# A change to a kernel

A Trainium2 kernel in Tile. Each change is traced through the code before it is run; then its result is given, and at the end why.

## The inputs

From the reference program:

~~~python
D_MODEL = 1024
BATCH = 1
SEQ = 512
DEPTH = 2
N_MIXERS = 4
EPS = 1e-6
Q_BLOCK = 128
D_FF = 4 * D_MODEL
DSA_HEADS = 8
DSA_HEAD_DIM = D_MODEL // DSA_HEADS
IDX_HEADS = 8
IDX_DIM = 64
TOPK_MAX = 256
DSA_IN = 3 * D_MODEL + IDX_HEADS * IDX_DIM + IDX_DIM + IDX_HEADS
CONV_WIDTH = 31
MLA_HEADS = 16
MLA_Q_LORA = 384
MLA_KV_LORA = 256
MLA_NOPE = 64
MLA_ROPE = 32
MLA_V = 64
ROPE_THETA = 10000.0
MLA_IN = MLA_Q_LORA + MLA_KV_LORA + MLA_ROPE
GDN_HEADS = 8
GDN_DK = 128
GDN_DV = 128
GDN_CONV = 4
GDN_CHUNK = 64
GDN_HK = GDN_HEADS * GDN_DK
GDN_HV = GDN_HEADS * GDN_DV
GDN_IN = 2 * GDN_HK + 2 * GDN_HV + 2 * GDN_HEADS
_first_inputs = first_inputs
_narrow_inputs = first_inputs
N_EVEN = (DEPTH + 1) // 2
N_ODD = DEPTH // 2
NORM_EPS = 1e-6
RG_WIDTH = D_MODEL
RG_HEADS = 8
RG_HEAD_DIM = RG_WIDTH // RG_HEADS
RG_CONV = 4
RG_C = 8.0
RG_CONV_LEFT = 2
SC_WIDTH = D_MODEL
SC_CONV = 3
SC_CONV_LEFT = 1
EVEN_IN = 2 * RG_WIDTH + 4 * SC_WIDTH
EVEN_MIX = RG_WIDTH + SC_WIDTH
def setup_inputs(seed=0):
    out = dict(first_inputs(seed))
    for name, value in second_inputs(seed + 1).items():
        if name != "x":
            out[name + "_2"] = value
    return out
def setup_inputs(seed=0):
    import zlib
    import numpy as np
    out = dict(_drawn_inputs(seed))
    spreads = {}
    factors = {'even_norm_post_2': 2.693,
     'rg_conv_b_2': 8.0,
     'rg_gate_b_2': 8.0,
     'odd_norm_post_2': 3.616,
     'gla_norm_g_2': 3.165}
    for name, (base, spread) in spreads.items():
        noise = np.random.default_rng([zlib.crc32(name.encode()), seed]).standard_normal(out[name].shape)
        drawn = base * np.exp(spread * noise) if base else spread * noise
        out[name] = __import__('jax').numpy.asarray(drawn.astype(out[name].dtype))
    for name, factor in factors.items():
        out[name] = (out[name] * factor).astype(out[name].dtype)
    return out
~~~

## The kernel

This version passes the check below. Parts that the changes do not touch are left out, as marked.

~~~python
from contextlib import ExitStack
import concourse.bass as bass
import concourse.tile as tile
from concourse import mybir
from concourse._compat import with_exitstack
F32 = mybir.dt.float32
F32R = mybir.dt.float32r
U32 = mybir.dt.uint32
AF = mybir.ActivationFunctionType
ALU = mybir.AluOpType
PSUM = bass.MemoryType.PSUM
P = 128
NT = 512
KD = 8
# ... lines 15 to 19 left out
NF = 80
# ... lines 21 to 38 left out
def tile_model(ctx, tc, xT, wall, gwall, vecs, wglr, wdw, dft, out, taps=None):
# ... lines 40 to 42 left out
    NPAIR = wall.shape[0]
    ctx.enter_context(tc.manual_schedule())
    const = ctx.enter_context(tc.tile_pool(name="const", bufs=1))
    stage = ctx.enter_context(tc.tile_pool(name="stage", bufs=1))
    ring = ctx.enter_context(tc.tile_pool(name="ring", bufs=1))
    big = ctx.enter_context(tc.tile_pool(name="big", bufs=1))
# ... lines 49 to 55 stand in the diff
    st = {"split": 0, "dma": 0, "lo": dve, "own": None, "credit": 0.0, "rot": 0}
    staged, ready, first_half = {}, {}, []
    def dma_to(p):
        while st["dma"] <= min(p, NPAIR - 1):
            j = st["dma"]
            t = stage.tile([P, 2048], F32, tag="stg", name="stg", bufs=PAIRS)
            if j == 0:
                nc.sync.dma_start(t[:, :1024], wall[j][:, :1024])
                first_half.append(t)
# ... lines 65 to 67 left out
            st["dma"] += 1
    def split_to(i):
        while st["split"] <= min(i, 2 * NPAIR - 1):
            c = st["split"]
            dma_to(c // 2 + PAIRS - 1)
            src = staged[c // 2][:, (c % 2) * 1024:(c % 2 + 1) * 1024]
            own = st["own"]
            hi = (own[0] if own else ring).tile([P, 1024], F32R, tag="whi", name="whi", bufs=own[1] if own else R)
            lo = (own[0] if own else ring).tile([P, 1024], F32R, tag="wlo", name="wlo", bufs=own[1] if own else R)
            act.activation(hi, src, AF.Copy)
            eng = st["lo"]
            eng.tensor_tensor(out=lo, in0=src, in1=hi, op=ALU.subtract)
            ready[c] = (hi, lo)
            if c % 2:
                del staged[c // 2]
            st["split"] += 1
    cur = [0]
    def weights(ahead=None):
        i = cur[0]
        cur[0] += 1
        split_to(i + (R - 1 if ahead is None else ahead))
# ... lines 89 to 94 stand in the diff
            g = bg.pop(0)
            try:
                next(g)
                bg.insert(st["rot"] if len(bg) >= st["rot"] else len(bg), g)
            except StopIteration:
                st["credit"] += 1.0
        if not bg:
            st["credit"] = 0.0
    def drain():
        while bg:
            step()
    def mac(o, hi, lo, k, w, xh, xl, first, last, ns=slice(0, NT)):
        pe.matmul(o, lhsT=hi[:, w], rhs=xh[:, k, ns], start=first, stop=False)
        pe.matmul(o, lhsT=hi[:, w], rhs=xl[:, k, ns], start=False, stop=False)
        pe.matmul(o, lhsT=lo[:, w], rhs=xh[:, k, ns], start=False, stop=last)
    def chunk(o, xh, xl, hook=0, wt=None, ks=range(KD)):
        hi, lo = wt or weights()
        for k in ks:
            mac(o, hi, lo, k, slice(k * P, (k + 1) * P), xh, xl, k == 0, k == KD - 1)
            if k % 2 and hook:
                step(hook)
# ... lines 116 to 132 stand in the diff
    nc.sync.dma_start(h[:, 0:2, :], xT[:, 0:2, :])
    dma_to(0)
    for k in range(2, KD, 2):
        nc.sync.dma_start(h[:, k:k + 2, :], xT[:, k:k + 2, :])
    nc.sync.dma_start(first_half[0][:, 1024:], wall[0][:, 1024:])
# ... lines 138 to 145 stand in the diff
    rs = const.tile([P, NT], F32, name="rs")
    rs2 = const.tile([P, NT], F32, name="rs2")
    sacc = const.tile([P, NT], F32, name="sacc")
    sacc2 = const.tile([P, NT], F32, name="sacc2")
    tmp_pool = [None]
    def tmp(name="t"):
        return tmp_pool[0].tile([P, NT], F32, tag="t", name=name, bufs=tmp_pool[1])
    def operand(k, g):
        act.activation(XH[:, k, :], h[:, k, :], AF.Copy, scale=g)
        dve.scalar_tensor_tensor(XL[:, k, :], h[:, k, :], g, XH[:, k, :].bitcast(F32), op0=ALU.mult, op1=ALU.subtract)
    def add_sq(k, src, acc, scale=1.0):
        if k == 0:
            act.activation(acc, src, AF.Square, scale=scale)
        else:
# ... lines 160 to 171 stand in the diff
    def split(dh, dl, src):
        act.activation(dh, src, AF.Copy)
        dve.tensor_tensor(out=dl, in0=src, in1=dh, op=ALU.subtract)
    def tap(name, src):
        if name in taps:
            nc.sync.dma_start(taps[name], src)
    with ExitStack() as d1:
        dp = d1.enter_context(tc.tile_pool(name="dsa", bufs=1))
        tmp_pool[:] = [dp, 5]
        kT = dp.tile([P, 8, NT], F32, name="kT")
        vS = dp.tile([P, 4, 1024], F32, name="vS")
        mb = [dp.tile([P, (j + 1) * P], F32, name=f"mb{j}") for j in range(4)]
        rT = dp.tile([P, 4], F32, name="rT")
        wiT = dp.tile([P, 4, 8], F32, name="wiT")
        kiT = dp.tile([P, NT], F32, name="kiT")
        ones64 = dp.tile([64, 64], F32, name="ones64")
        dve.memset(ones64, 1.0 / 64)
        dve.memset(mb[0], 0.0)
        pool.affine_select(mb[0], mb[0], pattern=[[-1, P]], compare_op=ALU.is_ge, fill=NEG, base=0, channel_multiplier=1)
        for k in range(KD):
            operand(k, V("gmix", k))
# ... lines 193 to 221 stand in the diff
            act.activation(wiT, pt.rearrange("p (j c) -> p j c", j=4)[:, :, 64:72], AF.Copy, scale=8 ** -0.5 * 64 ** -0.5)
            yield
            mu = psum("b", "kimu")
            pe.matmul(mu[0:64], lhsT=ones64, rhs=kw[0:64], start=True, stop=True)
            yield
            d = tmp("kid")
            dve.tensor_tensor(out=d[0:64], in0=kw[0:64], in1=mu[0:64], op=ALU.subtract)
            sq = tmp("kisq")
            act.activation(sq[0:64], d[0:64], AF.Square)
            yield
            va = psum("b", "kivar")
            pe.matmul(va[0:64], lhsT=ones64, rhs=sq[0:64], start=True, stop=True)
            yield
            sd = tmp("kisd")
            act.activation(sd[0:64], va[0:64], AF.Sqrt, bias=eps[0:64])
            ri = tmp("kiri")
            dve.reciprocal(ri[0:64], sd[0:64])
# ... lines 239 to 244 stand in the diff
            for hh in range(8):
                r0 = (hh % 2) * 64
                s = psum("b", "idx")
                pe.matmul(s[:, :w], lhsT=qi[r0:r0 + 64, hh // 2, j * P:(j + 1) * P], rhs=kiT[r0:r0 + 64, :w], start=True, stop=True)
                t = tmp("rl")
# ... lines 250 to 252 left out
                else:
                    dve.scalar_tensor_tensor(score[j], t[:, :w], wiT[:, j, hh:hh + 1], score[j], op0=ALU.mult, op1=ALU.add)
                yield
            pool.affine_select(score[j][:, j * P:], score[j][:, j * P:], pattern=[[-1, P]], compare_op=ALU.is_ge, fill=NEG, base=0, channel_multiplier=1)
            tap(f"score{j}", score[j])
            src = score[j]
            for r in range(TOPK // 8):
                dve.max(m8, src)
                dve.match_replace(work[j], m8, src, GONE)
                src = work[j]
                yield
            dve.tensor_tensor(out=mb[j], in0=work[j], in1=score[j], op=ALU.is_equal)
# ... lines 265 to 278 stand in the diff
            for c in range(4):
                hi, lo = weights()
                for kk in range(2):
                    k = 2 * c + kk
                    wh = hi[:, kk * 512:(kk + 1) * 512]
                    wl = lo[:, kk * 512:(kk + 1) * 512]
                    for t in range(4):
                        xs = slice(t * P, (t + 1) * P)
# ... lines 287 to 293 stand in the diff
        d2.close()
        st["lo"] = dve
        ap = d1.enter_context(tc.tile_pool(name="att", bufs=1))
        OH = ap.tile([P, KD, NT], F32R, name="OH")
        OL = ap.tile([P, KD, NT], F32R, name="OL")
        sc = 128 ** -0.5
        def attend():
# ... lines 301 to 303 left out
            def logits(u):
# ... lines 305 to 308 left out
                lm = tmp("lm")
                mx = ap.tile([P, 1], F32, tag="mx", name="mx", bufs=4)
                dve.tensor_tensor_reduce(lm[:, :w], l[:, :w], mb[j], 1.0, GONE, op0=ALU.add, op1=ALU.max, accum_out=mx)
                nm = ap.tile([P, 1], F32, tag="nm", name="nm", bufs=4)
                dve.tensor_scalar(nm, mx, -sc, None, op0=ALU.mult)
                pr = ap.tile([P, NT], F32, tag="pr", name="pr", bufs=3)
                sm = ap.tile([P, 1], F32, tag="sm", name="sm", bufs=4)
                act.activation(pr[:, :w], lm[:, :w], AF.Exp, scale=sc, bias=nm, accum_out=sm)
                ri = ap.tile([P, 1], F32, tag="ri", name="ri", bufs=4)
# ... lines 318 to 320 left out
                live[u] = (pr, dg)
            def transp(u):
                hd, j = u
                pr, dg = live[u]
                t = psum("b", "pT")
                for s in range(j + 1):
                    pe.matmul(t[:, s * P:(s + 1) * P], lhsT=pr[:, s * P:(s + 1) * P], rhs=dg, start=True, stop=True)
                pt = ap.tile([P, NT], F32, tag="pt", name="pt", bufs=2)
                act.activation(pt[:, :(j + 1) * P], t[:, :(j + 1) * P], AF.Copy)
                live[u] = pt
            def pv(u):
                hd, j = u
                pt = live.pop(u)
                if j == 0:
                    onow[hd] = psum("c", "o")
                o = onow[hd]
                for s in range(j + 1):
                    pe.matmul(o[:, j * P:(j + 1) * P], lhsT=vS[:, s, hd * P:(hd + 1) * P], rhs=pt[:, s * P:(s + 1) * P], start=s == 0, stop=s == j)
# ... lines 339 to 344 stand in the diff
                    yield
                if 0 <= i - 2 < n:
                    transp(units[i - 2])
                if 0 <= i - 4 < n:
# ... lines 349 to 351 left out
        for m in range(8):
            o = psum("mm", "q")
            chunk(o, XH, XL, hook=2 if m else 0)
            q = dp.tile([P, NT], F32, tag="q", name="q", bufs=3)
            dve.tensor_tensor(out=q, in0=o, in1=rs, op=ALU.mult)
            qh[m] = q
# ... lines 358 to 373 stand in the diff
            dve.tensor_tensor(out=h[:, m, :], in0=o, in1=h[:, m, :], op=ALU.add)
            new_h(m, V("gmlp", m))
    tap("h1", h)
    def mlp(nextg, after):
        with ExitStack() as e:
            mp = e.enter_context(tc.tile_pool(name="mlp", bufs=1))
            tmp_pool[:] = [mp, 8]
            UH = mp.tile([P, KD, NT], F32R, name="UH")
            UL = mp.tile([P, KD, NT], F32R, name="UL")
            acc = mp.tile([P, KD, NT], F32, name="acc")
            for g in range(4):
# ... lines 385 to 391 stand in the diff
                    act.activation(r, o, AF.Relu)
                    u = tmp("u")
                    dve.tensor_tensor(out=u, in0=r, in1=r, op=ALU.mult)
                    act.activation(UH[:, m, :], u, AF.Copy)
                    pool.tensor_tensor(out=UL[:, m, :], in0=u, in1=UH[:, m, :], op=ALU.subtract)
                for m in range(8):
                    o = psum("mm", "w2")
                    chunk(o, UH, UL)
                    a = acc[:, m, :]
                    if g == 0:
                        act.activation(a, o, AF.Copy)
                    elif g < 3:
                        dve.tensor_tensor(out=a, in0=o, in1=a, op=ALU.add)
                    else:
                        t = tmp("y")
                        dve.tensor_tensor(out=t, in0=o, in1=a, op=ALU.add)
                        dve.tensor_tensor(out=t, in0=t, in1=rs2, op=ALU.mult)
                        dve.tensor_tensor(out=h[:, m, :], in0=h[:, m, :], in1=t, op=ALU.add)
                        after(m)
    mlp(None, lambda m: new_h(m, V("gmix", 8 + m)))
# ... lines 412 to 418 stand in the diff
        cd = cp.tile([P, NDFT], F32, name="cd")
        wn = cp.tile([TAPS, 1024], F32, name="wn")
        nc.sync.dma_start(cd, dft)
        nc.sync.dma_start(wn, wdw)
        fwd = [[cd[:, (2 * i + j) * NF:(2 * i + j + 1) * NF] for j in range(2)] for i in range(2)]
        fw = [cd[0:TAPS, (4 + i) * NF:(5 + i) * NF] for i in range(2)]
        inv = [cd[0:NF, 6 * NF + i * P:6 * NF + (i + 1) * P] for i in range(2)]
        Wf = [cp.tile([NF, 1024], F32, name=f"Wf{i}") for i in range(2)]
        sS = cp.tile([P, NT], F32, name="sS")
        E1 = cp.tile([P, NT], F32, name="E1")
        dsum = cp.tile([P, NT], F32, name="dsum")
# ... lines 430 to 435 stand in the diff
                    pe.matmul(o[0:NF], lhsT=fw[i], rhs=wn[:, c * 512:(c + 1) * 512], start=True, stop=True)
                    act.activation(Wf[i][:, c * 512:(c + 1) * 512], o[0:NF], AF.Copy)
                    yield
        def centre(m, last=False):
            ym = y[:, m, :]
            dve.tensor_tensor(out=ym, in0=ym, in1=sS, op=ALU.subtract)
            eng = dve if last else pool
            if m == 0:
                act.activation(dsum, ym, AF.Copy)
                act.activation(sacc, ym, AF.Square)
            else:
                eng.tensor_tensor(out=dsum, in0=dsum, in1=ym, op=ALU.add)
                t = tmp("sq")
# ... lines 449 to 458 stand in the diff
            f = [psum("a", "re"), psum("b", "im")]
# ... lines 460 to 485 stand in the diff
                    pool.tensor_tensor(out=sS, in0=y[:, 0, :], in1=y[:, 1, :], op=ALU.add)
                elif m > 1:
                    pool.tensor_tensor(out=sS, in0=sS, in1=y[:, m, :], op=ALU.add)
                if m == 3:
# ... lines 490 to 493 left out
                    act.activation(sS, c, AF.Copy)
                    for q in range(4):
                        centre(q)
                        yield
            else:
                centre(m, m == 7)
            yield
# ... lines 501 to 539 stand in the diff
            act.activation(z, ym, AF.Identity, scale=V("lng", m), bias=V("lnb", m))
            dve.tensor_tensor(out=z, in0=z, in1=sg, op=ALU.mult)
            split(YH[:, m, :], YL[:, m, :], z)
# ... lines 543 to 549 stand in the diff
    def after_last(m):
        operand(m, gfe[:, m:m + 1])
        add_sq(m, h[:, m, :], sacc)
        add_sq(m, h[:, m, :], sacc2, scale=V("gfin", m))
    mlp(None, after_last)
    tap("h4", h)
    with ExitStack() as e:
        ep = e.enter_context(tc.tile_pool(name="even", bufs=1))
        tmp_pool[:] = [ep, 6]
        sz = ep.tile([P, KD, NT], F32, name="sz")
        yb = ep.tile([P, KD, NT], F32, name="yb")
# ... lines 561 to 564 left out
        gp = e2.enter_context(tc.tile_pool(name="rg", bufs=1))
        def softplus_neg():
            lam = V("rlam", 0, 16)
# ... lines 568 to 571 left out
            de = gp.tile([P, 16], F32, name="de")
            dve.tensor_scalar(de, ex, 2.0, None, op0=ALU.add)
            dve.reciprocal(de, de)
            s = gp.tile([P, 16], F32, name="s1")
            dve.tensor_tensor(out=s, in0=ex, in1=de, op=ALU.mult)
            s2 = gp.tile([P, 16], F32, name="s2")
            dve.tensor_tensor(out=s2, in0=s, in1=s, op=ALU.mult)
            pl = gp.tile([P, 16], F32, name="pl")
            dve.memset(pl, 1.0 / 19)
            for n in (17, 15, 13, 11, 9, 7, 5, 3, 1):
                dve.tensor_tensor(out=pl, in0=pl, in1=s2, op=ALU.mult)
                dve.tensor_scalar(pl, pl, 1.0 / n, None, op0=ALU.add)
            dve.tensor_tensor(out=pl, in0=pl, in1=s, op=ALU.mult)
            mn = gp.tile([P, 16], F32, name="mn")
            dve.tensor_scalar(mn, lam, -1.0, 0.0, op0=ALU.mult, op1=ALU.max)
            dve.scalar_tensor_tensor(cx, pl, 2.0, mn, op0=ALU.mult, op1=ALU.add)
# ... lines 588 to 605 stand in the diff
            gw["st"] = t
        def rg(m):
# ... lines 608 to 623 stand in the diff
            for k in range(1, 4):
                dve.scalar_tensor_tensor(u, xa[:, k:k + NT], vec[:, w0 + k:w0 + k + 1], u, op0=ALU.mult, op1=ALU.add)
            yield
            uh = gp.tile([P, NT], F32R, tag="uah", name="uah", bufs=2)
            ul = gp.tile([P, NT], F32R, tag="ual", name="ual", bufs=2)
            split(uh, ul, u)
# ... lines 630 to 635 stand in the diff
                    w = slice(q * P, (q + 1) * P)
                    o = psum("a" if g else "b", "gate")
                    pe.matmul(o, lhsT=wh[:, w], rhs=uh, start=True, stop=False)
                    pe.matmul(o, lhsT=wh[:, w], rhs=ul, start=False, stop=False)
                    pe.matmul(o, lhsT=wl[:, w], rhs=uh, start=False, stop=True)
                    s = gp.tile([P, NT], F32, tag="ri", name="ri", bufs=5)
# ... lines 642 to 647 stand in the diff
            act.activation(sg, sz[:, m, :], AF.Sigmoid)
            pool.tensor_tensor(out=sz[:, m, :], in0=sz[:, m, :], in1=sg, op=ALU.mult)
            th, aa, hs = [], [], []
            for d in range(2):
                t = gp.tile([P, NT], F32, tag="th", name="th", bufs=2)
                act.activation(t, si[d, 0], AF.Tanh, scale=cx[:, 2 * m + d:2 * m + d + 1])
                th.append(t)
                pool.tensor_tensor(out=si[d, 1], in0=si[d, 1], in1=u, op=ALU.mult)
            yield
            for d in range(2):
                a = gp.tile([P, NT], F32, tag="aa", name="aa", bufs=2)
                act.activation(a, si[d, 0], AF.Exp, scale=ncx[:, 2 * m + d:2 * m + d + 1])
                act.activation(si[d, 0], a, AF.Square)
                dve.scalar_tensor_tensor(th[d], si[d, 0], 1.0, th[d], op0=ALU.add, op1=ALU.mult)
                aa.append(a)
            yield
            for d in range(2):
                act.activation(th[d], th[d], AF.Sqrt)
                dve.tensor_tensor(out=th[d], in0=si[d, 1], in1=th[d], op=ALU.mult)
                hh = gp.tile([P, NT], F32, tag="hh", name="hh", bufs=2)
                if d == 0:
                    dve.tensor_tensor_scan(hh, aa[d], th[d], 0.0, op0=ALU.mult, op1=ALU.add)
                else:
                    dve.tensor_tensor_scan(hh[:, ::-1], aa[d][:, ::-1], th[d][:, ::-1], 0.0, op0=ALU.mult, op1=ALU.add)
                hs.append(hh)
                yield
            pool.tensor_tensor(out=hs[0], in0=hs[0], in1=hs[1], op=ALU.add)
            pool.tensor_tensor(out=sz[:, m, :], in0=sz[:, m, :], in1=hs[0], op=ALU.mult)
            yield
        gate_load(0)
        def do_xa(m):
# ... lines 679 to 686 stand in the diff
            dve.tensor_tensor(out=xa[:, 2:NT + 2], in0=o, in1=rs2, op=ALU.mult)
            xas[m] = xa
            bg.append(rg(m))
        def do_za(m):
            o = psum("mm", "za")
            chunk(o, XH, XL, hook=RGH)
            dve.tensor_tensor(out=sz[:, m, :], in0=o, in1=rs2, op=ALU.mult)
            zas.add(m)
        for kind, m in XZ:
            (do_xa if kind == "x" else do_za)(m)
        for m in range(8):
            o = psum("mm", "gc")
            chunk(o, XH, XL, hook=RGH)
            gcs = tmp("gc")
            act.activation(gcs, o, AF.Copy)
            o = psum("mm", "xb")
            chunk(o, XH, XL, hook=RGH)
            pr = tmp("gx")
# ... lines 705 to 727 left out
        drain()
# ... lines 729 to 736 left out
        acc = yb
# ... lines 738 to 753 left out
        oqk = banks8()
        kouter(oqk, XH, XL, each=next_x)
    tap("h5", h)
    with ExitStack() as e:
# ... lines 758 to 760 left out
        gp = e2.enter_context(tc.tile_pool(name="gla", bufs=1))
        vS = gp.tile([P, 4, 1024], F32, name="vS2")
        qk = gp.tile([P, 8, NT], F32, name="qk")
        qkb = gp.tile([P, 8, NT], F32, name="qkb")
        lrT = gp.tile([P, NT], F32, name="lrT")
        rT = gp.tile([P, 4], F32, name="rT2")
        wgl = gp.tile([48, NT], F32, name="wgl")
        nc.sync.dma_start(wgl[0:16], wglr[0])
        nc.sync.dma_start(wgl[32:48], wglr[1])
        rst = gp.tile([P, NT], F32, name="rst")
# ... lines 771 to 774 left out
        for d in range(2):
            mf = gp.tile([P, P], F32, name=f"mf{d}")
            pool.memset(mf, 1.0)
            s = 1 if d == 0 else -1
            pool.affine_select(mf, mf, pattern=[[s, P]], compare_op=ALU.is_ge, fill=0.0, base=0, channel_multiplier=-s)
            mk.append(mf.bitcast(U32)[:, None, :].to_broadcast([P, 4, P]))
# ... lines 781 to 800 stand in the diff
        qs = 128 ** -0.5
        def decay(hd):
            la, ex, C = {}, {}, {}
            for d in range(2):
# ... lines 805 to 807 left out
                b = V("bgl", d * 4 + hd)
                az = tmp("az")
                act.activation(az, z, AF.Abs, bias=b)
                act.activation(az, az, AF.Exp, scale=-1.0)
                t = tmp("la")
                dve.tensor_scalar(t, z, b, 0.0, op0=ALU.add, op1=ALU.min)
                la[d], ex[d] = t, az
                yield
            for d in range(2):
                act.activation(ex[d], ex[d], AF.Ln, bias=1.0)
# ... lines 818 to 836 left out
            for d in (1, 0):
                dst = qkb if d else qk
# ... lines 839 to 845 left out
        def head(hd):
# ... lines 847 to 884 left out
            sq = []
            for eh in range(2):
                o = psum("a", "go")
                ec = slice(hd * 256 + eh * P, hd * 256 + (eh + 1) * P)
                eu = slice(eh * P, (eh + 1) * P)
                for p in range(4):
                    pp = slice(p * P, (p + 1) * P)
# ... lines 892 to 896 left out
                t = tmp("osq")
                act.activation(t, o, AF.Square)
                sq.append(t)
# ... lines 900 to 911 stand in the diff
                m = 2 * hd + eh
                while m not in sr:
                    yield
                pool.tensor_tensor(out=sr[m], in0=on, in1=sr[m], op=ALU.mult)
                done.append(m)
# ... lines 917 to 919 left out
        bg.extend(decay(i) for i in range(4))
        for g in range(2):
            acc = [psum("mm", "v0"), psum("mm", "v1"), psum("a", "v2"), psum("a", "v3")]
            for c in range(4):
                hi, lo = weights()
                for kk in range(2):
                    k = 2 * c + kk
                    wh = hi[:, kk * 512:(kk + 1) * 512]
                    wl = lo[:, kk * 512:(kk + 1) * 512]
# ... lines 929 to 936 left out
        drain()
        bg.extend(head(hd) for hd in range(4))
# ... lines 939 to 956 left out
        for _ in ts:
            pass
        e2.close()
        yp = e.enter_context(tc.tile_pool(name="yout", bufs=1))
        st["own"] = (yp, 8)
        acc = yp.tile([P, KD, NT], F32, name="yacc")
        wts = []
        HN = NT // 2
        for half in range(2):
            hs = slice(half * HN, (half + 1) * HN)
            for m in range(8):
                if half == 0:
                    wts.append(weights())
                hi, lo = wts[m]
                o = psum("mm", "wod")
                for k in range(KD):
                    mac(o[:, :HN], hi, lo, k, slice(k * P, (k + 1) * P), XH, XL, k == 0, k == KD - 1, hs)
                act.activation(acc[:, m, hs], o[:, :HN], AF.Copy, scale=V("opost", m))
                if m == 0:
                    act.activation(sacc[:, hs], o[:, :HN], AF.Square)
                else:
                    t = tmp("sq")
# ... lines 979 to 988 stand in the diff
                eng.tensor_tensor(out=h[:, m, hs], in0=h[:, m, hs], in1=acc[:, m, hs], op=ALU.add)
                if m % 2:
                    nc.sync.dma_start(out[:, m - 1:m + 1, hs], h[:, m - 1:m + 1, hs])
def _dft():
    import numpy as np
    n = 2 * (NF - 1)
    f = np.arange(NF)
# ... lines 996 to 998 left out
    t[:, 0:NF], t[:, NF:2 * NF] = np.cos(own), -np.sin(own)
    before = ang(np.arange(TAPS - 1))
    t[P - TAPS + 1:, 2 * NF:3 * NF], t[P - TAPS + 1:, 3 * NF:4 * NF] = np.cos(before), -np.sin(before)
    taps = ang(TAPS - 1 - np.arange(TAPS))
    t[:TAPS, 4 * NF:5 * NF], t[:TAPS, 5 * NF:6 * NF] = np.cos(taps), -np.sin(taps)
    c = np.where((f == 0) | (f == NF - 1), 1.0, 2.0)[:, None] / n
    t[:NF, 6 * NF:6 * NF + P], t[:NF, 6 * NF + P:] = c * np.cos(own.T), -c * np.sin(own.T)
    return t.astype(np.float32)
def _layout(a):
# ... lines 1008 to 1010 left out
    def cols(w, c0, c1):
# ... lines 1012 to 1087 left out
    gw = f("rg_gate_w_2")[0]
# ... lines 1089 to 1112 left out
~~~

## The check

Each version is built for the chip and then run in the instruction-level simulator with its race detector on. The run must end, and the outputs must be finite and agree with the reference within bounds. A version can fail by a data race, a semaphore race, a deadlock, NaN or inf, wrong values, a read of memory that it has not written, or a refusal by the build. The simulator fills memory that was never written with NaN and refuses most reads of bytes that still belong to an earlier tile. Tile gives a tile its slot at its first write; tiles of one tag take their slots in the order in which the code first writes them, while other ready work may be reordered; a deadlock over slots is found when the kernel is built.

## Change 1, to the kernel above

~~~diff
--- before.py
+++ after.py
@@ -49,7 +49,7 @@
     ps = ctx.enter_context(tc.tile_pool(name="ps", bufs=1, space=PSUM))
     R = 3
     PAIRS = 2
-    RGH, XAB, DCH, HDH = 0.7, 6, 1.0, 2.0
+    RGH, XAB, DCH, HDH, TKH = 0.7, 6, 1.0, 2.0, 1.5
     def psum(tag, name):
         n = {"mm": 3, "a": 2, "b": 2, "c": 1}[tag]
         return ps.tile([P, NT], F32, tag=tag, name=name, bufs=n)
@@ -89,6 +89,13 @@
         return ready.pop(i)
     bg = []
     def step(n=1.0):
+        if n == "all":
+            for g in list(bg):
+                try:
+                    next(g)
+                except StopIteration:
+                    bg.remove(g)
+            return
         st["credit"] += n
         while st["credit"] >= 1.0 and bg:
             st["credit"] -= 1.0
@@ -116,17 +123,30 @@
     def banks8():
         return [psum(t, "ko") for t in ("mm", "mm", "mm", "a", "a", "b", "b", "c")]
     def kouter(outs, xh, xl, each=None):
+        if each:
+            each(0)
+            each(1)
+        last = []
         for k in range(KD):
             hi, lo = weights()
-            if each:
-                each(k)
-            for n in range(8):
-                mac(outs[n], hi, lo, k, slice(n * P, (n + 1) * P), xh, xl, k == 0, k == KD - 1)
+            if each and k + 2 < KD:
+                each(k + 2)
+            if k < KD - 2:
+                for n in range(8):
+                    mac(outs[n], hi, lo, k, slice(n * P, (n + 1) * P), xh, xl, k == 0, False)
+            else:
+                last.append((k, hi, lo))
+        for n in range(8):
+            for k, hi, lo in last:
+                mac(outs[n], hi, lo, k, slice(n * P, (n + 1) * P), xh, xl, False, k == KD - 1)
     vec = const.tile([P, NVEC], F32, name="vec")
     nc.sync.dma_start(vec, vecs)
     def V(name, i=0, n=1):
         o = VEC[name] + i
         return vec[:, o:o + n]
+    warm = const.tile([P, 1], F32, name="warm")
+    dve.memset(warm, 0.0)
+    act.activation(warm, warm, AF.Copy)
     h = big.tile([P, KD, NT], F32, name="h")
     XH = big.tile([P, KD, NT], F32R, name="XH")
     XL = big.tile([P, KD, NT], F32R, name="XL")
@@ -138,8 +158,8 @@
     ident = const.tile([P, P], F32, name="ident")
     dve.memset(ident, 1.0)
     pool.affine_select(ident, ident, pattern=[[-1, P]], compare_op=ALU.is_equal, fill=0.0, base=0, channel_multiplier=1)
-    onesD = const.tile([P, P], F32, name="onesD")
-    dve.memset(onesD, 1.0 / 1024)
+    onesc = const.tile([P, 1], F32, name="onesc")
+    dve.memset(onesc, 1.0 / 1024)
     eps = const.tile([P, 1], F32, name="eps")
     dve.memset(eps, EPS)
     dma_to(PAIRS - 1)
@@ -160,12 +180,32 @@
             t = tmp("sq")
             act.activation(t, src, AF.Square, scale=scale)
             pool.tensor_tensor(out=acc, in0=acc, in1=t, op=ALU.add)
-    def finish_rstd(src_acc, dst, ones=None):
+    def prime(func):
+        act.activation(warm, warm, func)
+    def means(m, acc, col, scale_col):
+        for j in range(4):
+            for a, src in enumerate(acc):
+                pe.matmul(m[:, col + j:col + j + 1], lhsT=src[:, j * P:(j + 1) * P], rhs=scale_col, start=a == 0, stop=a == len(acc) - 1)
+    def spread(dst, cols):
+        b = psum("c", "spread")
+        for j in range(4):
+            pe.matmul(b[:, j * P:(j + 1) * P], lhsT=cols[:, j:j + 1].to_broadcast([P, P]), rhs=ident, start=True, stop=True)
+        act.activation(dst, b, AF.Copy)
+    def small(name):
+        return const.tile([P, 4], F32, tag="small", name=name, bufs=6)
+    def rsqrt_cols(dst, src):
+        s = small("sd")
+        n = src.shape[-1]
+        act.activation(s[:, :n], src, AF.Sqrt, bias=eps)
+        dve.reciprocal(dst, s[:, :n])
+    rc = const.tile([P, 4], F32, name="rc")
+    def finish_rstd(acc, dst, between=None):
         m = psum("c", "mean")
-        pe.matmul(m, lhsT=ones if ones is not None else onesD, rhs=src_acc, start=True, stop=True)
-        s = tmp("sd")
-        act.activation(s, m, AF.Sqrt, bias=eps)
-        dve.reciprocal(dst, s)
+        means(m, [acc], 0, onesc)
+        rsqrt_cols(rc, m[:, 0:4])
+        if between:
+            between()
+        spread(dst, rc)
     def new_h(k, g):
         operand(k, g)
         add_sq(k, h[:, k, :], sacc)
@@ -193,29 +233,28 @@
             if k == 1:
                 split_to(0)
         for k in range(KD):
-            if k == 0:
-                dve.tensor_tensor(out=sacc, in0=h[:, 0, :], in1=h[:, 0, :], op=ALU.mult)
-            else:
-                t = tmp("sq")
-                dve.tensor_tensor(out=t, in0=h[:, k, :], in1=h[:, k, :], op=ALU.mult)
-                pool.tensor_tensor(out=sacc, in0=sacc, in1=t, op=ALU.add)
+            add_sq(k, h[:, k, :], sacc)
         d2 = ExitStack()
         pre = d2.enter_context(tc.tile_pool(name="pre", bufs=1))
         qi = pre.tile([P, 4, NT], F32, name="qi")
         score = [None] + [pre.tile([P, (j + 1) * P], F32, name=f"score{j}") for j in range(1, 4)]
         work = [None] + [pre.tile([P, (j + 1) * P], F32, name=f"work{j}") for j in range(1, 4)]
         m8 = pre.tile([P, 8], F32, name="m8")
-        o = psum("mm", "kiwi")
-        chunk(o, XH, XL)
-        st["lo"] = pool
-        finish_rstd(sacc, rs)
-        kw = tmp("kw")
-        dve.tensor_tensor(out=kw, in0=o, in1=rs, op=ALU.mult)
+        kw = dp.tile([P, NT], F32, name="kw")
+        first = [psum("mm", "kiwi")]
+        chunk(first[0], XH, XL)
+        for m in range(4):
+            first.append(psum("mm" if m < 2 else "a", "qi"))
+            chunk(first[-1], XH, XL)
+            if m == 1:
+                st["lo"] = pool
+                finish_rstd(sacc, rs)
+        dve.tensor_tensor(out=kw, in0=first[0], in1=rs, op=ALU.mult)
+        for m in range(4):
+            dve.tensor_tensor(out=qi[:, m, :], in0=first[1 + m], in1=rs, op=ALU.mult)
         def prep():
-            pt = psum("a", "rsT")
-            for j in range(4):
-                pe.transpose(pt[:, j * P:(j + 1) * P], rs[:, j * P:(j + 1) * P], ident)
-            act.activation(rT, pt.rearrange("p (j c) -> p j c", j=4)[:, :, 0], AF.Copy)
+            yield
+            act.activation(rT, rc, AF.Copy)
             pt = psum("a", "wiT")
             for j in range(4):
                 pe.transpose(pt[:, j * P:(j + 1) * P], kw[:, j * P:(j + 1) * P], ident)
@@ -239,6 +278,9 @@
             dve.tensor_tensor(out=d[0:64], in0=d[0:64], in1=ri[0:64], op=ALU.mult)
             dve.tensor_scalar(kiT[0:64], d[0:64], V("ikg")[0:64], V("ikb")[0:64], op0=ALU.mult, op1=ALU.add)
             nc.sync.dma_start(kiT[64:128], kiT[0:64])
+            yield
+            yield
+            yield
             yield
         def index(j):
             w = (j + 1) * P
@@ -265,14 +307,10 @@
             dve.tensor_scalar(mb[j], mb[j], NEG, None, op0=ALU.mult)
             yield
         bg.append(prep())
-        for m in range(4):
-            o = psum("mm", "qi")
-            chunk(o, XH, XL, hook=1)
-            dve.tensor_tensor(out=qi[:, m, :], in0=o, in1=rs, op=ALU.mult)
         bg.extend(index(j) for j in range(1, 4))
         for m in range(8):
             o = psum("mm", "k")
-            chunk(o, XH, XL, hook=1)
+            chunk(o, XH, XL, hook=TKH)
             dve.tensor_tensor(out=kT[:, m, :], in0=o, in1=rs, op=ALU.mult)
         for g in range(2):
             acc = [psum("mm", "v0"), psum("mm", "v1"), psum("a", "v2"), psum("a", "v3")]
@@ -287,7 +325,7 @@
                         pe.matmul(acc[t], lhsT=XH[:, k, xs], rhs=wh, start=k == 0, stop=False)
                         pe.matmul(acc[t], lhsT=XH[:, k, xs], rhs=wl, start=False, stop=False)
                         pe.matmul(acc[t], lhsT=XL[:, k, xs], rhs=wh, start=False, stop=k == KD - 1)
-                    step(2)
+                    step(2 * TKH)
             for t in range(4):
                 act.activation(vS[:, t, g * 512:(g + 1) * 512], acc[t], AF.Copy, scale=rT[:, t:t + 1])
         drain()
@@ -339,6 +377,8 @@
                 if j == 3:
                     split(OH[:, hd, :], OL[:, hd, :], o)
             n = len(units)
+            yield
+            yield
             for i in range(n + 4):
                 if i < n:
                     logits(units[i])
@@ -358,16 +398,19 @@
             if m == 0:
                 bg.append(attend())
         part = []
-        for i in range(2):
+        for i in range(3):
             o = psum("mm", "wo")
-            wt = weights(1 - i)
+            wt = weights(2 - i)
             chunk(o, OH, OL, hook=2, wt=wt, ks=range(KD - 2))
             part.append((o, wt))
+        for o, wt in part:
+            chunk(o, OH, OL, hook=0, wt=wt, ks=range(KD - 2, KD - 1))
         drain()
         for m in range(8):
-            if m < 2:
+            if m < 3:
                 o, wt = part[m]
-                chunk(o, OH, OL, wt=wt, ks=range(KD - 2, KD))
+                chunk(o, OH, OL, wt=wt, ks=range(KD - 1, KD))
+                split_to(cur[0] + m)
             else:
                 o = psum("mm", "wo")
                 chunk(o, OH, OL)
@@ -385,7 +428,7 @@
                 for m in range(8):
                     o = psum("mm", "w1")
                     chunk(o, XH, XL)
-                    if g == 0 and m == 0:
+                    if g == 0 and m == 4:
                         finish_rstd(sacc, rs)
                         dve.tensor_tensor(out=rs2, in0=rs, in1=rs, op=ALU.mult)
                     r = tmp("relu")
@@ -412,7 +455,7 @@
     tap("h2", h)
     with ExitStack() as e:
         cp = e.enter_context(tc.tile_pool(name="conv", bufs=1))
-        tmp_pool[:] = [cp, 9]
+        tmp_pool[:] = [cp, 6]
         YH = cp.tile([P, KD, NT], F32R, name="YH")
         YL = cp.tile([P, KD, NT], F32R, name="YL")
         y = cp.tile([P, KD, NT], F32, name="y")
@@ -430,6 +473,8 @@
         ones512 = cp.tile([P, P], F32, name="ones512")
         pool.memset(ones512, 1.0 / 512)
         def wfreq():
+            for _ in range(5):
+                yield
             for i in range(2):
                 for c in range(2):
                     o = psum("b", "wf")
@@ -449,10 +494,11 @@
                 act.activation(t, ym, AF.Square)
                 eng.tensor_tensor(out=sacc, in0=sacc, in1=t, op=ALU.add)
         def conv(m, u):
+            yield
             t = psum("b", "uT")
             for b in range(4):
                 pe.transpose(t[:, b * P:(b + 1) * P], u[:, b * P:(b + 1) * P], ident)
-            uT = cp.tile([P, NT], F32, tag="uT", name="uT", bufs=2)
+            uT = cp.tile([P, NT], F32, tag="uT", name="uT", bufs=1)
             act.activation(uT, t, AF.Copy)
             yield
             yield
@@ -460,26 +506,26 @@
             for i in range(2):
                 pe.matmul(f[i][0:NF], lhsT=fwd[0][i], rhs=uT, start=True, stop=False)
                 pe.matmul(f[i][0:NF, P:], lhsT=fwd[1][i], rhs=uT[:, :3 * P], start=False, stop=True)
-                yield
+            yield
             pr = {}
             for i in range(2):
                 for j in range(2):
-                    q = tmp("pq")
+                    q = cp.tile([NF, NT], F32, tag="pq", name="pq", bufs=6)
                     w = Wf[j][:, m * P:(m + 1) * P][:, None, :].to_broadcast([NF, 4, P])
-                    dve.tensor_tensor(out=q[0:NF].rearrange("p (b c) -> p b c", b=4), in0=f[i][0:NF].rearrange("p (b c) -> p b c", b=4), in1=w, op=ALU.mult)
+                    dve.tensor_tensor(out=q.rearrange("p (b c) -> p b c", b=4), in0=f[i][0:NF].rearrange("p (b c) -> p b c", b=4), in1=w, op=ALU.mult)
                     pr[i, j] = q
-            dve.tensor_tensor(out=pr[0, 0][0:NF], in0=pr[0, 0][0:NF], in1=pr[1, 1][0:NF], op=ALU.subtract)
-            dve.tensor_tensor(out=pr[0, 1][0:NF], in0=pr[0, 1][0:NF], in1=pr[1, 0][0:NF], op=ALU.add)
+            dve.tensor_tensor(out=pr[0, 0], in0=pr[0, 0], in1=pr[1, 1], op=ALU.subtract)
+            dve.tensor_tensor(out=pr[0, 1], in0=pr[0, 1], in1=pr[1, 0], op=ALU.add)
+            yield
             yield
             yield
             yield
             o = psum("a", "cv")
             for b in range(4):
                 bb = slice(b * P, (b + 1) * P)
-                pe.matmul(o[:, bb], lhsT=pr[0, 0][0:NF, bb], rhs=inv[0], start=True, stop=False)
-                pe.matmul(o[:, bb], lhsT=pr[0, 1][0:NF, bb], rhs=inv[1], start=False, stop=True)
+                pe.matmul(o[:, bb], lhsT=pr[0, 0][:, bb], rhs=inv[0], start=True, stop=False)
+                pe.matmul(o[:, bb], lhsT=pr[0, 1][:, bb], rhs=inv[1], start=False, stop=True)
             act.activation(y[:, m, :], o, AF.Identity, bias=V("bdw", m))
-            tap(f"cy{m}", y[:, m, :])
             yield
             if m < 4:
                 if m == 1:
@@ -501,39 +547,41 @@
         bg.append(wfreq())
         for m in range(8):
             o = psum("mm", "a2")
-            chunk(o, XH, XL, hook=1)
+            chunk(o, XH, XL, hook="all")
             if m == 0:
                 finish_rstd(sacc, rs)
             t2 = tmp("t2")
             dve.tensor_tensor(out=t2, in0=o, in1=rs, op=ALU.mult)
             sg = tmp("sg")
             act.activation(sg, t2, AF.Sigmoid, bias=V("bpw1", 8 + m))
+            if m == 7:
+                prime(AF.Sqrt)
             o = psum("mm", "a1")
-            chunk(o, XH, XL, hook=1.5)
+            chunk(o, XH, XL, hook="all")
             t1 = tmp("t1")
             dve.tensor_tensor(out=t1, in0=o, in1=rs, op=ALU.mult)
             u = cp.tile([P, NT], F32, tag="u", name="u", bufs=2)
             dve.scalar_tensor_tensor(u, t1, V("bpw1", m), sg, op0=ALU.add, op1=ALU.mult)
             bg.append(conv(m, u))
-        drain()
-        c1 = psum("c", "lnm")
-        pe.matmul(c1, lhsT=onesD, rhs=dsum, start=True, stop=True)
-        c2 = psum("b", "lnv")
-        pe.matmul(c2, lhsT=onesD, rhs=sacc, start=True, stop=True)
-        act.activation(E1, c1, AF.Copy)
-        t = tmp("e1s")
-        act.activation(t, c1, AF.Square)
-        s = tmp("sd")
-        dve.tensor_tensor(out=s, in0=c2, in1=t, op=ALU.subtract)
-        act.activation(s, s, AF.Sqrt, bias=eps)
-        dve.reciprocal(rs, s)
-        for m in range(8):
-            ym = y[:, m, :]
-            dve.tensor_tensor(out=ym, in0=ym, in1=E1, op=ALU.subtract)
+        while bg:
+            step("all")
+        c1 = psum("b", "lnm")
+        means(c1, [dsum], 0, onesc)
+        means(c1, [sacc], 4, onesc)
+        e1, v = small("e1"), small("v")
+        act.activation(e1, c1[:, 0:4], AF.Copy)
+        dve.tensor_tensor(out=v, in0=e1, in1=e1, op=ALU.mult)
+        dve.tensor_tensor(out=v, in0=c1[:, 4:8], in1=v, op=ALU.subtract)
+        rsqrt_cols(rc, v)
+        prime(AF.Sigmoid)
+        dve.tensor_tensor(out=e1, in0=e1, in1=rc, op=ALU.mult)
+        spread(rs, rc)
+        spread(E1, e1)
         outs = banks8()
         def lnorm(m):
             ym = y[:, m, :]
             dve.tensor_tensor(out=ym, in0=ym, in1=rs, op=ALU.mult)
+            dve.tensor_tensor(out=ym, in0=ym, in1=E1, op=ALU.subtract)
             z = tmp("z")
             sg = tmp("sg")
             act.activation(sg, ym, AF.Sigmoid, scale=V("lng", m), bias=V("lnb", m))
@@ -543,7 +591,9 @@
         kouter(outs, YH, YL, each=lnorm)
         for m in range(8):
             dve.scalar_tensor_tensor(h[:, m, :], outs[m], V("bpw2", m), h[:, m, :], op0=ALU.add, op1=ALU.add)
-            new_h(m, V("gmlp", 8 + m))
+            operand(m, V("gmlp", 8 + m))
+        for m in range(8):
+            add_sq(m, h[:, m, :], sacc)
     tap("h3", h)
     gfe = const.tile([P, 8], F32, name="gfe")
     dve.tensor_tensor(out=gfe, in0=V("gfin", 0, 8), in1=V("epre", 0, 8), op=ALU.mult)
@@ -588,18 +638,26 @@
             dve.tensor_scalar(cx, cx, 8.0, None, op0=ALU.mult)
             dve.tensor_scalar(ncx, cx, -1.0, None, op0=ALU.mult)
         def comb_scale():
-            finish_rstd(sacc, rs)
-            m = psum("c", "mean2")
-            pe.matmul(m, lhsT=onesD, rhs=sacc2, start=True, stop=True)
-            t = tmp("b")
-            dve.tensor_tensor(out=t, in0=rs, in1=rs, op=ALU.mult)
-            dve.tensor_tensor(out=t, in0=m, in1=t, op=ALU.mult)
-            s = tmp("sd")
-            act.activation(s, t, AF.Sqrt, bias=eps)
-            dve.reciprocal(rs2, s)
-            dve.tensor_tensor(out=rs2, in0=rs2, in1=rs, op=ALU.mult)
+            m = psum("c", "mean")
+            means(m, [sacc], 0, onesc)
+            means(m, [sacc2], 4, onesc)
+            rsqrt_cols(rc, m[:, 0:4])
+            t, r2 = small("t"), small("r2")
+            dve.tensor_tensor(out=t, in0=rc, in1=rc, op=ALU.mult)
+            dve.tensor_tensor(out=t, in0=m[:, 4:8], in1=t, op=ALU.mult)
+            rsqrt_cols(r2, t)
+            dve.tensor_tensor(out=r2, in0=r2, in1=rc, op=ALU.mult)
+            spread(rs2, r2)
+            spread(rs, rc)
             pool.tensor_tensor(out=rq, in0=rs2, in1=rs2, op=ALU.mult)
         xas, zas, gw = {}, set(), {}
+        def gate_split():
+            t = gw.pop("st")
+            wh = gp.tile([P, 1024], F32R, tag="gwh", name="gwh", bufs=1)
+            wl = gp.tile([P, 1024], F32R, tag="gwl", name="gwl", bufs=1)
+            act.activation(wh, t, AF.Copy)
+            pool.tensor_tensor(out=wl, in0=t, in1=wh, op=ALU.subtract)
+            gw["w"] = (wh, wl)
         def gate_load(g):
             t = gp.tile([P, 1024], F32, tag="gst", name="gst", bufs=1)
             nc.sync.dma_start(t, gwall[g])
@@ -608,16 +666,6 @@
             while m not in xas:
                 yield
             xa = xas.pop(m)
-            if m % 2 == 0:
-                t = gw.pop("st")
-                wh = gp.tile([P, 1024], F32R, tag="gwh", name="gwh", bufs=1)
-                wl = gp.tile([P, 1024], F32R, tag="gwl", name="gwl", bufs=1)
-                act.activation(wh, t, AF.Copy)
-                pool.tensor_tensor(out=wl, in0=t, in1=wh, op=ALU.subtract)
-                gw["w"] = (wh, wl)
-                if m < 6:
-                    gate_load(m // 2 + 1)
-            wh, wl = gw["w"]
             u = gp.tile([P, NT], F32, tag="ua", name="ua", bufs=2)
             w0 = VEC["rcw"] + m * 4
             dve.tensor_scalar(u, xa[:, 0:NT], vec[:, w0:w0 + 1], V("rcb", m), op0=ALU.mult, op1=ALU.add)
@@ -630,6 +678,7 @@
             yield
             yield
             si = {}
+            wh, wl = gw["w"]
             for d in range(2):
                 for g in range(2):
                     q = (m % 2) * 4 + d * 2 + g
@@ -642,6 +691,10 @@
                     act.activation(s, o, AF.Sigmoid, bias=V("rgb", m * 4 + d * 2 + g))
                     si[d, g] = s
                     yield
+            if m % 2 and m < 7:
+                gate_split()
+                if m < 5:
+                    gate_load(m // 2 + 2)
             while m not in zas:
                 yield
             sg = tmp("sg")
@@ -679,8 +732,17 @@
             o = psum("mm", "xa")
             chunk(o, XH, XL, hook=RGH)
             if m == 0:
+                xaw.append(o)
+                return
+            if m == 1:
                 comb_scale()
                 softplus_neg()
+                put_xa(0, xaw[0])
+                gate_split()
+                gate_load(1)
+            put_xa(m, o)
+        xaw = []
+        def put_xa(m, o):
             xa = gp.tile([P, NT + 3], F32, tag="xa", name="xa", bufs=XAB)
             pool.memset(xa[:, 0:2], 0.0)
             pool.memset(xa[:, NT + 2:], 0.0)
@@ -781,20 +843,19 @@
             t = gp.tile([P, 4, P], F32, name=f"Sm{d}")
             pool.memset(t, 0.0)
             Sm.append(t)
-        ones256 = gp.tile([P, P], F32, name="ones256")
+        ones256 = gp.tile([P, 1], F32, name="ones256")
         pool.memset(ones256, 1.0 / 256)
-        act.activation(qk[:, 7, :], oqk[7], AF.Copy)
-        finish_rstd(sacc, rs)
-        for m in (3, 4, 5, 6, 0, 1, 2):
-            dve.tensor_tensor(out=qk[:, m, :], in0=oqk[m], in1=rs, op=ALU.mult)
-        pool.tensor_tensor(out=qk[:, 7, :], in0=qk[:, 7, :], in1=rs, op=ALU.mult)
+        for m in (0, 1, 7):
+            act.activation(qk[:, m, :], oqk[m], AF.Copy)
         o = psum("mm", "lr")
         chunk(o, XH, XL)
+        finish_rstd(sacc, rs)
+        act.activation(rT, rc, AF.Copy)
         dve.tensor_tensor(out=lrT, in0=o, in1=rs, op=ALU.mult)
-        pt = psum("a", "rsT2")
-        for j in range(4):
-            pe.transpose(pt[:, j * P:(j + 1) * P], rs[:, j * P:(j + 1) * P], ident)
-        act.activation(rT, pt.rearrange("p (j c) -> p j c", j=4)[:, :, 0], AF.Copy)
+        for m in range(2, 7):
+            dve.tensor_tensor(out=qk[:, m, :], in0=oqk[m], in1=rs, op=ALU.mult)
+        for m in (0, 1, 7):
+            pool.tensor_tensor(out=qk[:, m, :], in0=qk[:, m, :], in1=rs, op=ALU.mult)
         GA = 1.0 / 16
         E = {}
         gam = {}
@@ -900,12 +961,13 @@
                 os_.append(o)
                 yield
             m = psum("c", "om")
-            for eh in range(2):
-                pe.matmul(m, lhsT=ones256, rhs=sq[eh], start=eh == 0, stop=eh == 1)
-            s = tmp("osd")
-            act.activation(s, m, AF.Sqrt, bias=eps)
+            means(m, sq, 0, ones256)
+            rh = small("rh")
+            rsqrt_cols(rh, m[:, 0:4])
+            yield
             ri = tmp("ori")
-            dve.reciprocal(ri, s)
+            spread(ri, rh)
+            yield
             for eh in range(2):
                 on = tmp("on")
                 dve.scalar_tensor_tensor(on, os_[eh], V("glg", eh), ri, op0=ALU.mult, op1=ALU.mult)
@@ -979,10 +1041,13 @@
                     act.activation(t[:, :HN], o[:, :HN], AF.Square)
                     pool.tensor_tensor(out=sacc[:, hs], in0=sacc[:, hs], in1=t[:, :HN], op=ALU.add)
             mt = psum("c", "mean")
-            pe.matmul(mt[:, :HN], lhsT=onesD, rhs=sacc[:, hs], start=True, stop=True)
-            s = tmp("sd")
-            act.activation(s[:, :HN], mt[:, :HN], AF.Sqrt, bias=eps)
-            dve.reciprocal(rs[:, hs], s[:, :HN])
+            for j in range(2):
+                pe.matmul(mt[:, j:j + 1], lhsT=sacc[:, half * HN + j * P:half * HN + (j + 1) * P], rhs=onesc, start=True, stop=True)
+            rsqrt_cols(rc[:, 0:2], mt[:, 0:2])
+            b = psum("c", "spread")
+            for j in range(2):
+                pe.matmul(b[:, j * P:(j + 1) * P], lhsT=rc[:, j:j + 1].to_broadcast([P, P]), rhs=ident, start=True, stop=True)
+            act.activation(rs[:, hs], b[:, :HN], AF.Copy)
             for m in range(8):
                 eng = pool if m in (3, 6) else dve
                 eng.tensor_tensor(out=acc[:, m, hs], in0=acc[:, m, hs], in1=rs[:, hs], op=ALU.mult)
~~~

### Trace

1. Hunks, in order.
   - `TKH` added; `step` gains an "all" mode.
   - `kouter`: `each` runs two ahead, and chunks 6 and 7 are held to a closing n-loop.
   - `warm` added; `onesD` [P,P] becomes `onesc` [P,1].
   - `means`, `spread`, `small` (6 slots), `rsqrt_cols`, `rc` added; `finish_rstd` rewritten around PSUM tag "c" (1 slot).
   - DSA start: five projections held in mm×3 and a×2; `kw` gets its own tile.
   - `prep`, `attend`: extra yields. `wo`: three partial chunks.
   - mlp: rstd moved to m=4.
   - conv: tag "t" 9 to 6, "uT" 2 to 1, new "pq"×6; layer norm by columns.
   - rg: gate split moved; x0 deferred to x1.
   - gla: q/k evacuation and head norm. End: column rstd per half.

2. `means` arithmetic. `pe.matmul(m[:, col + j:col + j + 1], lhsT=src[:, j * P:(j + 1) * P], rhs=scale_col` gives m[p, j] = sum over k of src[k, 128j+p]/1024, the mean for token 128j+p. Does `start` on a later column spoil an earlier one? The Trainium skill's PSUM page states that first_mm clears the bank's bits and not its data. Every column's group is closed before the next starts, including the two-term `sq` case, where a=0 and a=1 are adjacent. Values survive.

3. `spread` uses lhsT `cols[:, j:j+1].to_broadcast([P, P])` and rhs `ident`: out[p, n] = sum over k of cols[k, j]·ident[k, n] = cols[n, j]. That is the row vector on all partitions, which the old ones-matmul gave. Both operands are fp32 in SBUF and the output is PSUM. The zero step lies in the free dimension and dim 0 still steps one row.

4. Tag "c" has one slot. In `finish_rstd`, `m` is last read by the Sqrt, emitted before `spread` writes its tile. In `comb_scale`, `m[:, 4:8]` is read before the first spread. In conv, "lnm" is in "b" and the two spreads follow each other, each copied out by ACT. In the halves, `mt` is read before `b`. No read of the old tile comes after the new write.

5. DSA start. mm: kiwi, qi0, qi1; a: qi2, qi3; c: mean, then spread. That is 6 of 8 banks. `finish_rstd` needs none of the five held tiles, and the DVE multiplies release them before `prep` writes "wiT" in "a". `rc` is written in `rsqrt_cols` before `act.activation(rT, rc, AF.Copy)`; rc[p, j] has rT's layout. `prep` completes long before the v stage takes both "a" slots: eight k chunks give 8·6 = 48 advances.

6. `wo` weight slots. `weights(2 - i)` asks ahead 2, 1, 0, so the last split is chunk a+2: three held in R=3. After part 0's k=7, `split_to(cur[0] + m)` splits a+3, whose slot is chunk a's, already fully read. m=1 gives a+4 and m=2 gives a+5; m=3 then calls `weights()` for a+3, which asks for a+5. Consistent.

7. Is `OH[:, 6]` written before the k=6 pass, which now precedes `drain()`? Take 32 units, head-major as `if j == 0: onow[hd]` implies, and at most two advances per trip (lines 349 to 351 are left out). Advances 1 and 2 are the new yields; the pv part of trip i is at most advance 4+2i. q chunks m=1..7 give 56 advances and the three partial chunks give 18, 74 in all. Head 6, j=3 is unit 27, pv at i=31, advance 66. Head 5 is unit 23, i=27, advance 58; part 0 reads k=5 after 60. Logits for head m need `qh[m]`: unit 4 runs at advance 11, in chunk m=2, after `qh[1]` is set. All precede their readers.

8. `kouter` slots. Call the chunks 0 to 9 locally. At k=7 `weights()` runs `split_to(i + 2)`, splitting chunk 9 into chunk 6's slot, while chunk 6's `mac` calls are emitted after it. Live: 6, 7, 8 and 9 against 3 slots. Is it a cycle? The write of hi 9 on ACT and of lo 9 wait for PE's closing loop. That loop needs hi/lo 6 and 7, split earlier, and XH/XL rows 6 and 7, emitted by `each(6)` at k=4 and `each(7)` at k=5. It needs nothing from behind the chunk-9 split on ACT, DVE or Pool. PE therefore finishes, the slot frees and chunk 9 follows. Ready matmuls may pass a blocked write, so the build finds a stall rather than a cycle.

9. `kouter` sums. k=0 starts; k=1..5 and 6 accumulate; k=7 has stop. Each `outs[n]` has a whole bank. Order within a bank is k=6 then 7. Correct.

10. mlp. With rstd at m=4, do trips m<4 use `rs`? They use only relu and square; `rs2` is first read at g=3. `sacc` is rewritten only by `after(m)` in g=3. Closed.

11. conv under "all": 8 advances per m. `wfreq` waits 5, then writes its four pieces at advances 6 to 9; conv 0, appended after 8, multiplies by `Wf` at its fifth, advance 13. For one conv: uT is written at 2 and read at 4; the next uT comes 8 later, so one slot suffices. "pq": four are written at 5, two live until 9, and the next four come at 13. `sS` is final near conv 3's tenth advance; conv 4 centres eight later. The sums still arrive in m order.

12. Conv tags in PSUM: "f" (a and b) is written at 4 and read at 5, "cv" (a) is written and copied within one advance, and the next conv's "uT" (b) falls at this conv's tenth. Two slots of each hold. Lines 490 to 493 are left out, so the tag there is not judged.

13. Layer norm: v = E[y²] − e1², rc = 1/sqrt(v+eps), e1·rc spread to E1. `ym*rs - E1` equals (y − mean)·rs. `warm` only sees Copy, Sqrt and Sigmoid of finite values.

14. rg. Group 0 is split and group 1 loaded at x1; rg(1) splits 1 and loads 2; rg(3) splits 2 and loads 3; rg(5) splits 3. Each `gw.pop("st")` has its load. rg(0) and rg(1) enter together, and rg(2) fetches `gw["w"]` after them. Could a z trip read `rs2` before `comb_scale` at x1? `XZ` stands in omitted lines; no printed line shows z before x1.

15. gla: 0, 1 and 7 are copied, freeing two mm banks and "c"; "lr", mean and spread fit there. The Pool multiplies touch only SBUF, `qk` and `rs`. The head norm allocates "om" and "spread" each within one advance. `rh` stays in one of six small slots across one yield.

16. Final halves: lhsT starts at `half * HN + j * P`, two columns, `rs[:, hs]` from 256 columns. Right.

17. Space in conv: tags lose 8 KiB and "pq" adds 12 KiB. The printed pools come to about 99 KiB beside about 98 KiB of stage, ring, big and const, under 208 KiB. DSA gains 2 KiB and stands near 200 KiB.

18. Weighing: no fault follows from the printed lines. The riskiest access is the chunk-9 split into chunk 6's slot in `kouter`. It closes because `mac(outs[n], hi, lo, k, ..., False, k == KD - 1)` depends only on work emitted before that split. The unseen `XZ` order remains. The forecast is a pass.

Verdict before the run: it passes the check (chance of passing: 68 in 100).

### Result

The version passed the check.

## Why change 1 passed

A near version read memory that it had not written, or went out of bounds:

~~~text
RuntimeError: Attempt to read data for sbuf tensor OH_1100 (id: 133) accessed memory that's potentially conflicting with
  - score3_167 (line 240, id: 43)
  - work1_168 (line 241, id: 44)
  - work2_169 (line 241, id: 45)
~~~

From that version to this one:

~~~diff
--- before.py
+++ after.py
@@ -184,6 +184,6 @@
         act.activation(warm, warm, func)
     def means(m, acc, col, scale_col):
-        for a, src in enumerate(acc):
-            for j in range(4):
+        for j in range(4):
+            for a, src in enumerate(acc):
                 pe.matmul(m[:, col + j:col + j + 1], lhsT=src[:, j * P:(j + 1) * P], rhs=scale_col, start=a == 0, stop=a == len(acc) - 1)
     def spread(dst, cols):
@@ -402,6 +402,8 @@
             o = psum("mm", "wo")
             wt = weights(2 - i)
-            chunk(o, OH, OL, hook=2, wt=wt, ks=range(KD - 1))
+            chunk(o, OH, OL, hook=2, wt=wt, ks=range(KD - 2))
             part.append((o, wt))
+        for o, wt in part:
+            chunk(o, OH, OL, hook=0, wt=wt, ks=range(KD - 2, KD - 1))
         drain()
         for m in range(8):
~~~

The weak point is the early `wo` work, which reads `OH` while `attend()` is still writing it one head at a time.

Chunks m=1 to 7 of q advance `attend()` 7·8 = 56 times. Head 6's last `pv` (unit 27, i=31) falls in advance 4+2·31 = 66. Only then does `split(OH[:, hd, :], OL[:, hd, :], o)` fill the whole row.

The near version ran `ks=range(KD - 1)` in one go. Part 0 reached k=6 after hooks at k=1, 3 and 5, so at 56+6 = 62 advances, before 66.

`OH` comes from the "att" pool, opened after `d2.close()`. The bytes therefore still counted as `score3`, `work1` and `work2`, the tiles the message names. The message does not name the reading matmul; part 0's k=6 is the likely one, from the count.

In the passing version `ks=range(KD - 2)` stops at k=5, and `ks=range(KD - 2, KD - 1)` runs after all three parts, at 56+18 = 74. Part 0's k=5 is read at 60, and head 5 is written at 58. k=7 waits for `drain()`.

The deciding rule, no read of bytes still belonging to an earlier tile, is the checker's, shown by the message. The order of reads and writes comes from the code.

On a chip. No chip run of this version is shown, and a pass in the simulator leaves that open.

The trace in hindsight. The forecast was right. Step 7 covers the place of the near failure: its 66 for head 6, 74 for the k=6 pass, and 58 against 60 for head 5 all recount.



Step 7 assumed the head-major unit order and the yields in left-out lines; the message fits that count. Step 14 rested on the unseen `XZ`. Step 8's "Ready matmuls may pass a blocked write" leaned on builder behaviour. The pass settles for this check that the closing loop of `kouter` builds without a slot cycle and that the gate order holds. Step 18 ranked `kouter` riskiest, while the near failure lay in step 7's place.

To carry over. When a consumer loop is moved ahead of the drain of a generator that fills its operand, count the advances made before each slice is read against the advance that writes it, for the earliest consumer rather than the last.
